# A change to a kernel

A Trainium2 kernel in raw Bass. Each change is traced through the code before it is run; then its result is given, and at the end why.

## The inputs

From the reference program:

~~~python
D_MODEL = 2048
BATCH = 1
SEQ = 512
DEPTH = 1
BLOCK = 128
ROPE_THETA = 10000.0
LN_EPS = 1e-5
A_HEADS = 16
A_KV_HEADS = 2
A_GROUP = A_HEADS // A_KV_HEADS
A_HEAD_DIM = 64
A_WINDOW = 128
A_WIDTH = A_HEADS * A_HEAD_DIM
A_KV_WIDTH = A_KV_HEADS * A_HEAD_DIM
B_PATTERNS = ((128, 1), (512, 4), (2048, 16))
B_N_GROUPS = len(B_PATTERNS)
B_HEADS_PER_GROUP = 4
B_HEAD_DIM = 128
B_GROUP_WIDTH = B_HEADS_PER_GROUP * B_HEAD_DIM
B_QKV_WIDTH = B_N_GROUPS * B_GROUP_WIDTH
B_OUT_WIDTH = B_GROUP_WIDTH
N_BRANCHES = 2
IN_SIZES = (A_WIDTH, A_KV_WIDTH, A_KV_WIDTH, A_WIDTH,
            B_QKV_WIDTH, B_QKV_WIDTH, B_QKV_WIDTH, B_OUT_WIDTH,
            D_MODEL, D_MODEL)
D_IN = sum(IN_SIZES)
IN_OFFSETS = tuple(int(o) for o in np.cumsum(IN_SIZES)[:-1])
DN_ALPHA = float((2 * DEPTH) ** 0.25)
DN_BETA = float((8 * DEPTH) ** -0.25)
kernel_name = "hybrid_swa_sink_dilated_gated_deepnorm"
_drawn_inputs = setup_inputs
def setup_inputs(seed: int = 0) -> dict:
    key = jax.random.key(seed)
    ks = jax.random.split(key, 10)
    x = jax.random.normal(ks[0], (BATCH, SEQ, D_MODEL), jnp.float32)
    positions = jnp.broadcast_to(jnp.arange(SEQ, dtype=jnp.int32)[None, :], (BATCH, SEQ))
    col_scale = np.concatenate([
        np.full((n,), DN_BETA if i in (2, 6) else 1.0, np.float32) for i, n in enumerate(IN_SIZES)])
    w_in = (jax.random.normal(ks[1], (DEPTH, D_MODEL, D_IN), jnp.float32)
            * (D_MODEL ** -0.5) * jnp.asarray(col_scale))
    b_gate = 0.01 * jax.random.normal(ks[2], (DEPTH, N_BRANCHES, D_MODEL), jnp.float32)
    sinks = 0.5 * jax.random.normal(ks[3], (DEPTH, A_HEADS), jnp.float32)
    w_pa = jax.random.normal(ks[4], (DEPTH, A_WIDTH, D_MODEL), jnp.float32) * (A_WIDTH ** -0.5) * DN_BETA
    w_pb = jax.random.normal(ks[5], (DEPTH, B_OUT_WIDTH, D_MODEL), jnp.float32) * (B_OUT_WIDTH ** -0.5) * DN_BETA
    w_out = jax.random.normal(ks[6], (DEPTH, D_MODEL, D_MODEL), jnp.float32) * (D_MODEL ** -0.5) * DN_BETA
    ln_g = 1.0 + 0.02 * jax.random.normal(ks[7], (DEPTH, D_MODEL), jnp.float32)
    ln_b = 0.02 * jax.random.normal(ks[8], (DEPTH, D_MODEL), jnp.float32)
    return {"x": x, "positions": positions, "w_in": w_in, "b_gate": b_gate, "sinks": sinks,
            "w_pa": w_pa, "w_pb": w_pb, "w_out": w_out, "ln_g": ln_g, "ln_b": ln_b}
def setup_inputs(seed=0):
    import zlib
    import numpy as np
    out = dict(_drawn_inputs(seed))
    spreads = {}
    factors = {'w_in': 3.684,
     'b_gate': 27.455,
     'sinks': 37.309,
     'w_pa': 5.534,
     'w_pb': 6.467,
     'w_out': 4.201,
     'ln_g': 7.989,
     'ln_b': 8.087}
    for name, (base, spread) in spreads.items():
        noise = np.random.default_rng([zlib.crc32(name.encode()), seed]).standard_normal(out[name].shape)
        drawn = base * np.exp(spread * noise) if base else spread * noise
        out[name] = __import__('jax').numpy.asarray(drawn.astype(out[name].dtype))
    for name, factor in factors.items():
        out[name] = (out[name] * factor).astype(out[name].dtype)
    return out
~~~

## The kernel

This version passes the check below. Parts that the changes do not touch are left out, as marked.

~~~python
from contextlib import ExitStack
import concourse.bass as bass
from concourse import mybir
F32 = mybir.dt.float32
F32R = mybir.dt.float32r
I32 = mybir.dt.int32
ALU = mybir.AluOpType
ACT = mybir.ActivationFunctionType
P = 128
SEQ = 512
D = 2048
NR = 4
KT = D // P
A_HEADS, A_KV, A_DH = 16, 2, 64
B_GROUPS, B_HEADS, B_DH = 3, 4, 128
A_WIDTH = A_HEADS * A_DH
KV_WIDTH = A_KV * A_DH
GW = B_HEADS * B_DH
QA = 0
KA = QA + A_WIDTH
GA = KA + 2 * KV_WIDTH
QB = GA + A_WIDTH
KB = QB + B_GROUPS * GW
VB = KB + B_GROUPS * GW
GB = VB + B_GROUPS * GW
MG = GB + GW
ALPHA = 2.0 ** 0.25
EPS = 1e-5
A_SCALE = A_DH ** -0.5
B_SCALE = B_DH ** -0.5
MASKED = -1.0e30
RING = 4
LOADS = 4
SLOT = 1024
PRO_JOBS = 12
A_ITERS, A_JOBS, A_UNITS = 4, 8, 8
B_JOBS, B_UNITS = 24, 4
M_ITERS, M_JOBS = 8, 12
O_ITERS, O_JOBS = 4, 8
AHEAD = 2
def job_a(i): return i * A_JOBS + PRO_JOBS
def job_b(h): return h * B_JOBS + (PRO_JOBS + A_ITERS * A_JOBS)
def job_m(n): return n * M_JOBS + (PRO_JOBS + A_ITERS * A_JOBS + B_HEADS * B_JOBS)
def job_o(n): return n * O_JOBS + (PRO_JOBS + A_ITERS * A_JOBS + B_HEADS * B_JOBS + M_ITERS * M_JOBS)
def fills_a(bank, i): return i
def fills_b(bank, h): return h * (3 if bank < 3 else 2) + fills_a(bank, A_ITERS)
def fills_m(bank, n): return n * 2 + fills_b(bank, B_HEADS)
def fills_o(bank, n): return n + fills_m(bank, M_ITERS)
def unit_a(i): return i * A_UNITS
def unit_b(h): return h * B_UNITS + A_ITERS * A_UNITS
def stages(starts, normalise, turn_probs, values):
    plan = {}
    for name, late in (("values", values), ("turn_probs", turn_probs), ("normalise", normalise), ("scores", 0)):
        for u, start in enumerate(starts):
            plan.setdefault(start + late, []).append((name, u))
    return plan
A_PLAN = stages([3 + u * 3 for u in range(A_UNITS)], 2, 3, 5)
B_PLAN = stages([1 + u * 5 for u in range(B_UNITS)], 3, 4, 7)
B_PLAN_MERGE = stages([u * 3 for u in range(B_UNITS)], 1, 2, 4)
def groups(spec, together=2):
    job = 0
    for g, (jobs, banks) in enumerate(spec):
        apart = jobs - together
        order = [(q, bank) for q in range(apart) for bank in banks]
        order += [(q, bank) for bank in banks for q in range(apart, jobs)]
        for n, (q, bank) in enumerate(order):
            released = n == 0 or order[n - 1][1] == banks[-1]
            yield job + q, g, q, bank, q == 0, q == jobs - 1, bank == banks[0], released
        job += jobs
A_BLOCKS = list(groups([(8, (0, 1, 2, 3))]))
B_BLOCKS = list(groups([(8, (0, 1, 2)), (8, (0, 1, 2, 3)), (8, (0, 1, 2, 3))]))
M_BLOCKS = list(groups([(4, (0, 1)), (4, (2, 3)), (2, (0, 1)), (2, (2, 3))], 1))
O_BLOCKS = list(groups([(8, (0, 1, 2, 3))], 1))
O_BLOCKS_LAST = list(groups([(8, (0, 1, 2, 3))], RING))
LN_SPLIT = 1408
def build(nc, xT, x, pos, w_in, gate_bias, sinks, w_pa, w_pb, w_out, ln_g, ln_b, rope_rows, mask_a_in, mask_b_in, out):
    with ExitStack() as ctx:
        base = (nc.sbuf_base + 63) // 64 * 64
        fence = ctx.enter_context(nc.sbuf_tensor("arena", [P, (nc.sbuf_usable_end - base - 64) // 4], F32))
        del fence
        top = [base]
        def at(name, offset, shape, dt=F32):
            return nc.alloc_sbuf_tensor_at(name, shape, dt, offset=offset)
        def sb(name, shape, dt=F32):
            n = 4
            for s in shape[1:]:
                n *= s
            where, top[0] = top[0], top[0] + (n + 31) // 32 * 32
            assert top[0] <= nc.sbuf_usable_end
            return at(name, where, shape, dt)
        def sem(name):
            return ctx.enter_context(nc.semaphore(name))
# ... lines 93 to 99 left out
        shared_at = top[0]
        q_b, k_b = sb("q_b", [P, B_GROUPS, SEQ]), sb("k_b", [P, B_GROUPS, SEQ])
# ... lines 102 to 106 left out
        q_a = at("q_a", branch_at, [P, 2, SEQ])
        gate_a = at("gate_a", branch_at + 4096, [P, 2, SEQ])
        v_hi_a, v_lo_a = (at(n, branch_at + where, [P, 4, A_KV, P], F32R)
                          for n, where in (("v_hi_a", 8192), ("v_lo_a", 12288)))
        mask_a = at("mask_a", branch_at + 16384, [P, 2 * P])
        probsT_lo = at("probsT_lo", branch_at + 17408, [P, 4, P], F32R)
        q_raw = at("q_raw", shared_at, [P, 2, SEQ])
        probs_a = at("probs_a", shared_at + 6144, [P, 2, 2, 2 * P + 3])
        q_split = at("q_split", og_at + 8 * 2048, [P, 4, SEQ], F32R)
        k_hi_a, k_lo_a = (at(n, og_at + 4 * 12 * SEQ + 8 * 2048 + where, [P, A_KV, SEQ], F32R)
                          for n, where in (("k_hi_a", 0), ("k_lo_a", 4096)))
        angle, turns = (at(n, shared_at + 2048 * k, [P, SEQ]) for k, n in enumerate(("angle", "turns")))
        rests = [at(f"rest{k}", where, [P, SEQ]) for k, where in
                 enumerate((shared_at + 2 * 2048, branch_at + 2048, branch_at + 4096, branch_at + 6144))]
        pos_row = at("pos_row", shared_at + 3 * 2048, [P, SEQ], I32)
        k_rot = at("k_rot", shared_at + 4 * 2048, [P, SEQ])
# ... lines 123 to 127 left out
        shifted = sb("shifted", [P, SEQ])
        tables_at = top[0]
        cos_a, sin_a, cos_b, sin_b = (sb(n, [P, SEQ]) for n in ("cos_a", "sin_a", "cos_b", "sin_b"))
# ... lines 131 to 141 left out
        acc = [ctx.enter_context(nc.psum_tensor(f"acc{b}", [P, SEQ], F32)) for b in range(4)]
        ps_scores = ctx.enter_context(nc.psum_tensor("ps_scores", [P, 2 * SEQ], F32))
        ps_turn = ctx.enter_context(nc.psum_tensor("ps_turn", [P, SEQ], F32))
        ps_out = ctx.enter_context(nc.psum_tensor("ps_out", [P, SEQ], F32))
        raw_in = [sem(f"raw_in{s}") for s in range(RING)]
        x_lo_done, kv_full, k_read = sem("x_lo_done"), sem("kv_full"), sem("k_read")
        hi_done, lo_done, slot_used = sem("hi_done"), sem("lo_done"), sem("slot_used")
        full, free = [sem(f"full{b}") for b in range(4)], [sem(f"free{b}") for b in range(4)]
        small_in, mask_b_in_sem, row_in, store = sem("small_in"), sem("mask_b_loaded"), sem("row_in"), sem("store")
        x_in = [sem(f"x_in{r}") for r in range(NR)]
        pos_in = sem("pos_in")
        ident_step, table_step, table_arg, table_done = sem("ident_step"), sem("table_step"), sem("table_arg"), sem("table_done")
        sink_step, sink_set = sem("sink_step"), sem("sink_set")
        rope_parts, rope_done = sem("rope_parts"), sem("rope_done")
        v_out, v_turned, v_hi_ready, v_a_ready = sem("v_out"), sem("v_turned"), sem("v_hi_ready"), sem("v_a_ready")
        q_out, q_read = sem("q_out"), sem("q_read")
        k_split, q_hi_done, q_ready = sem("k_split"), sem("q_hi_done"), sem("q_ready")
        sig_ready = sem("sig_ready")
        masked_ready = sem("masked_ready")
        scores_ready, rowmax_ready, negmax_ready = sem("scores_ready"), sem("rowmax_ready"), sem("negmax_ready")
        probs_ready, probsT_psum, probsT_ready = sem("probs_ready"), sem("probsT_psum"), sem("probsT_ready")
        probsT_rest, recip_ready, normalised = sem("probsT_rest"), sem("recip_ready"), sem("normalised")
# ... lines 164 to 176 left out
        out_v = out.rearrange("b (j r) d -> r (b j) d", r=NR)
        def by_block(t):
            return t.rearrange("p (b r j) -> p r b j", b=4, r=NR)
        def by_residue(t):
            return t.rearrange("p (r b j) -> p r b j", b=4, r=NR)
        def twice(t):
            return t.rearrange("p b v (c d) -> p (b v) c d", c=2)
        def turned_v():
            return ps_turn.rearrange("p (n d) -> p n d", d=A_DH).unsqueeze(2).to_broadcast([P, 8, 2, A_DH])
# ... lines 186 to 188 left out
            def job(n, first, off, pieces):
                slot = off % RING
                loads = reversed(list(pieces(raw[:, slot, :])))
                if not first:
                    sp.wait_ge(lo_done, n + (off - RING + 1 - PRO_JOBS + 4))
                for dst, src in loads:
                    sp.dma_start(dst, src).then_inc(raw_in[slot], 16)
            def wait_split(n):
                m, part = divmod(n, 3)
                if part == 0:
                    sp.wait_ge(lo_done, m + 1)
                else:
                    sp.wait_ge(x_lo_done, 2 * m + part)
            def halves(dst, src):
                return [(dst[h:h + P // 2], src[h:h + P // 2]) for h in (0, P // 2)]
            def load_a(i, q):
                def pieces(t):
                    for half, col in enumerate((QA, GA)):
                        for k in range(2):
                            c = 512 * half + 256 * k
                            src = w_in_v[:, 2 * q + k, col:col + A_WIDTH].rearrange("p (v c) -> p v c", v=A_KV)
                            yield (t[:, c:c + 256].rearrange("p (v c) -> p v c", v=A_KV), src[:, :, bass.ds(i * P, P)])
                return pieces
# ... lines 212 to 236 left out
            def load_o(n, q):
                return lambda t: [part for k in range(2)
                                  for part in halves(t[:, 512 * k:512 * k + 512], w_out_v[:, 2 * q + k, bass.ds(n * 512, 512)])]
# ... lines 240 to 260 left out
            def iter_a(i, done):
                for q in range(done, A_JOBS):
                    job(job_a(i), False, q, load_a(i, q))
            def iter_b(h, first):
                for k in range(B_JOBS):
                    job(job_b(h), False, k, load_b(h, k // 8, k % 8))
                    if first and k == 15:
                        sp.wait_ge(og_ready, 2 * A_ITERS)
                        sp.dma_start(mask_b[:], mask_b_in).then_inc(mask_b_in_sem, 16)
            def iter_m(n):
                for k in range(M_JOBS):
                    g, q = ((0, k) if k < 4 else (1, k - 4) if k < 8 else (2, k - 8) if k < 10 else (3, k - 10))
                    job(job_m(n), False, k, load_m(n, g, q))
# ... lines 274 to 306 left out
            def low(dst, slot, hi, n):
                pool.wait_ge(hi_done, n + 1)
                nc.gpsimd.tensor_tensor(dst, raw[:, slot, :], hi.bitcast(F32), ALU.subtract).then_inc(lo_done, 1)
# ... lines 310 to 322 left out
        def _(act):
            def high(n, off):
                s = off % RING
                act.wait_ge(raw_in[s], n * (16 * LOADS // RING) +
                            (16 * LOADS * (off // RING + 1) - 16 * (LOADS - 1) * PRO_JOBS // RING))
                act.wait_ge(slot_used, n + (off - 2 * RING - RING + 1))
                nc.scalar.activation(w_hi[:, s, :], raw[:, s, :], ACT.Copy).then_inc(hi_done, 1)
# ... lines 330 to 338 left out
            def exps_b(u, a):
                act.wait_ge(negmax_ready, a + 1)
                nc.scalar.activation(probs_b[:], probs_b[:], ACT.Exp, bias=negmax[:, u % 2, 0:1], scale=B_SCALE,
                                     accum_out=denom[:, u % 2, 0:1]).then_inc(probs_ready, 1)
            def probs_out(kind, u, a):
                act.wait_ge(probsT_psum, a + 1)
                if kind == "b" or u:
                    act.wait_ge(out_psum, a)
                c = 2 if kind == "a" and u < 2 else 0
                dst = (probsT_hi if kind == "a" else probsT)[:, c:4, :]
                src = ps_turn[:, c * P:4 * P].rearrange("p (c q) -> p c q", q=P)
                nc.scalar.activation(dst, src, ACT.Copy).then_inc(probsT_ready, 1)
            def attend(kind, plan, g, first_unit):
                for stage, u in plan.get(g, ()):
                    if stage == "scores":
                        (exps_a if kind == "a" else exps_b)(u, first_unit + u)
                    if stage == "turn_probs":
                        probs_out(kind, u, first_unit + u)
            for n in range(PRO_JOBS):
                m, part = divmod(n, 3)
                act.wait_ge(raw_in[n % RING], 16 * (n // RING + 1))
                k = 4 * m + 2 * (part - 1)
                dst = w_hi[:, m, :] if part == 0 else x_hi[:, k:k + 2, :].rearrange("p k c -> p (k c)")
                nc.scalar.activation(dst, raw[:, n % RING, :], ACT.Copy).then_inc(hi_done, 1)
            for off in range(AHEAD):
                high(job_a(0), off)
            def sines(k):
                table, col = ((cos_a, None), (sin_a, 3), (cos_b, None), (sin_b, 1))[k]
                act.wait_ge(table_arg, k + 1)
                scale = 1.0 if col is None else rope_col[:, col:col + 1]
                nc.scalar.activation(table[:], rests[k][:], ACT.Sin, scale=scale).then_inc(table_done, 1)
            def iter_a(i, with_attention):
                for g, (job, _, _, bank, _, last, opens, _) in enumerate(A_BLOCKS):
                    if opens:
                        high(job_a(i), job + AHEAD)
                    if with_attention:
                        attend("a", A_PLAN, g, unit_a(i - 1))
                    if not with_attention and g == 2:
                        act.wait_ge(kv_full, 2)
                        nc.scalar.activation(by_block(vT_a[:]), by_residue(ps_out[:]), ACT.Copy).then_inc(v_out, 1)
                    if not with_attention and g in (13, 21):
                        for k in (0, 1) if g == 13 else (2, 3):
                            sines(k)
                    if not with_attention and g == 10:
                        act.wait_ge(v_turned, 1)
                        nc.scalar.activation(twice(v_hi_a), turned_v(), ACT.Copy).then_inc(v_hi_ready, 1)
                    if last and bank < 2:
                        act.wait_ge(full[bank], fills_a(bank, i) + 1)
                        if with_attention:
                            act.wait_ge(q_read, i * 2 + (bank - 1))
                        elif bank == 0:
                            act.wait_ge(table_done, 4)
                        nc.scalar.activation(q_raw[:, bank, :], acc[bank][:], ACT.Copy).then_inc(q_out, 1)
                        act.wait_ge(q_out, i * 2 + (bank + 1))
                        act.sem_inc(free[bank], 1)
                    if last and bank >= 2:
                        act.wait_ge(full[bank], fills_a(bank, i) + 1)
                        if not with_attention and bank == 2:
                            act.wait_ge(table_done, 4)
                        if with_attention and bank == 2:
                            act.wait_ge(og_ready, i * 2)
                        nc.scalar.activation(by_block(gate_a[:, bank - 2, :]), by_residue(acc[bank][:]), ACT.Sigmoid)\
                            .then_inc(sig_ready, 1)
            def iter_b(h, first):
                for g, (job, group, _, bank, _, last, opens, _) in enumerate(B_BLOCKS):
                    if opens:
                        high(job_b(h), job + AHEAD)
                    if first:
                        attend("a", A_PLAN, g, unit_a(A_ITERS - 1))
                    else:
                        attend("b", B_PLAN, g, unit_b(h - 1))
                    if last and group == 1 and bank == 3:
                        act.wait_ge(full[3], fills_b(3, h) + 1)
                        act.wait_ge(og_ready, h + 2 * A_ITERS)
                        nc.scalar.activation(gate_b[:], acc[3][:], ACT.Sigmoid).then_inc(sig_ready, 1)
                    if last and group == 2:
                        act.wait_ge(full[bank], fills_b(bank, h) + (3 if bank < 3 else 2))
                        act.wait_ge(out_psum, unit_b(h))
                        nc.scalar.activation(v_b[:, bank, :], acc[bank][:, 0:384], ACT.Copy).then_inc(free[bank], 1)
            def iter_m(n, first, last_iter):
                for g, (job, group, _, bank, _, last, opens, _) in enumerate(M_BLOCKS):
                    if opens:
                        high(job_m(n), job + AHEAD)
                    if first:
                        attend("b", B_PLAN_MERGE, g, unit_b(B_HEADS - 1))
                    if last and group < 2:
                        act.wait_ge(full[bank], fills_m(bank, n) + 1)
                        if not first and bank % 2 == 0:
                            act.wait_ge(merged_ready, n * 2)
                        part, t = (part_a, part_b)[group], bank % 2
                        nc.scalar.activation(part[:, t, :], acc[bank][:], ACT.Sigmoid,
                                             bias=gbias[:, bass.ds(n * 2 + (KT * group + t), 1)]).then_inc(merge_sig, 1)
                    if last_iter and group == 2 and job == 8 and bank == 1:
                        merged_high(0, 4, 12)
                        merged_high(4, 8, 12)
                    if last_iter and group == 2 and job == 9 and bank == 1:
                        merged_high(8, 12, 12)
                        merged_high(12, 14, 14)
            def merged_high(lo, hi, ready):
                act.wait_ge(merged_ready, ready)
                act.wait_ge(full[3], fills_m(3, M_ITERS - 1) + 1)
                nc.scalar.activation(x_hi[:, lo:hi, :], merged[:, lo:hi, :], ACT.Copy).then_inc(merged_hi_ready, 1)
            def iter_o(n, last_iter):
                for g, (job, _, _, bank, _, last, opens, _) in enumerate(O_BLOCKS):
                    if opens and not (last_iter and job + AHEAD >= O_JOBS):
                        high(job_o(n), job + AHEAD)
# ... lines 445 to 466 left out
        def _(dve):
            step = [0]
            def chain(instruction):
                step[0] += 1
                instruction.then_inc(table_step, 1)
                dve.wait_ge(table_step, step[0])
# ... lines 473 to 478 left out
            def reduce_angle(dst, src, unit, offset):
                chain(nc.vector.tensor_scalar(turns[:], src, 1.0 / (two_pi * unit), offset, ALU.mult, ALU.add))
                chain(nc.vector.tensor_scalar(turns[:], turns[:], magic, -magic, ALU.add, ALU.add))
                for k, c in enumerate((c1, c2, c3)):
                    chain(nc.vector.scalar_tensor_tensor(dst, turns[:], -c * unit, src if k == 0 else dst,
                                                         ALU.mult, ALU.add))
            def x_low(e):
                n = 3 * (e // 2) + 1 + e % 2
                dve.wait_ge(hi_done, n + 1)
                lo, hi = (t[:, 2 * e:2 * e + 2, :].rearrange("p k c -> p (k c)") for t in (x_lo, x_hi))
                nc.vector.tensor_tensor(lo, raw[:, n % RING, :], hi.bitcast(F32), ALU.subtract).then_inc(x_lo_done, 1)
# ... lines 490 to 500 left out
                nc.vector.tensor_scalar(rest[:], rest[:], pi, None, ALU.min).then_inc(table_arg, 1)
            dve.wait_ge(small_in, 48)
            nc.vector.tensor_scalar(sink_pair[:, :, 0], sink_row[:], 1.0 / A_SCALE, None, ALU.mult).then_inc(sink_step, 1)
            nc.vector.tensor_scalar(sink_pair[:, :, 1], sink_row[:], -1.0, None, ALU.mult).then_inc(sink_step, 1)
            dve.wait_ge(sink_step, 2)
            dve.wait_ge(table_done, 2)
            def rope(dst, src, src_full, src_free, filled, done, parts_done, half, cos, sin):
                dve.wait_ge(src_full, filled)
                dve.wait_ge(rope_done, done)
                to_order, from_order = (by_block, by_residue) if half == 32 else (lambda t: t, lambda t: t)
                nc.vector.tensor_tensor(to_order(dst), from_order(src[:]), from_order(cos[:]), ALU.mult)\
                    .then_inc(rope_parts, 1)
                parts = P // half
                for k in range(parts):
                    to, frm = slice(half * k, half * (k + 1)), slice(half * (k ^ 1), half * ((k ^ 1) + 1))
                    last = nc.vector.tensor_tensor(to_order(shifted[to, :]), from_order(src[frm, :]),
                                                   from_order(sin[frm, :]), ALU.mult)
                    last.then_inc(src_free if k == parts - 1 else rope_parts, 1)
                dve.wait_ge(rope_parts, parts_done)
                dve.wait_ge(src_free, filled)
                nc.vector.tensor_tensor(dst, dst, shifted[:], ALU.add).then_inc(rope_done, 1)
            parts_a, parts_b = 4, 2
            def mask_max_a(u, a):
                b, j = divmod(u, 2)
                lo = P if b == 0 else 0
                dve.wait_ge(scores_ready, a + 1)
                if u >= 2:
                    dve.wait_ge(probsT_psum, a - 1)
                nc.vector.tensor_copy(probs_a[:, j, :, 2 * P:2 * P + 1], probs_a[:, j, :, 2 * P + 1:2 * P + 2])
                masked = probs_a[:, j, :, lo:2 * P]
                nc.vector.tensor_tensor(masked, ps_scores[:].rearrange("p (h k) -> p h k", h=2)[:, :, lo:2 * P],
                                        mask_a[:, lo:2 * P].unsqueeze(1).to_broadcast([P, 2, 2 * P - lo]), ALU.add)\
                    .then_inc(masked_ready, 1)
                dve.wait_ge(masked_ready, a + 1)
                nc.vector.tensor_reduce(rowmax[:, j, :], masked, mybir.AxisListType.X, ALU.max).then_inc(rowmax_ready, 1)
                dve.wait_ge(rowmax_ready, a + 1)
                nc.vector.scalar_tensor_tensor(negmax[:, j, :], rowmax[:, j, :], -A_SCALE, probs_a[:, j, :, 2 * P + 2],
                                               ALU.mult, ALU.min).then_inc(negmax_ready, 1)
            def mask_max_b(u, a):
                dve.wait_ge(scores_ready, a + 1)
                dve.wait_ge(probsT_psum, a)
                nc.vector.tensor_tensor(probs_b[:, 0:SEQ], ps_scores[:, 0:SEQ], mask_b[:, u * SEQ:(u + 1) * SEQ], ALU.add)
                nc.vector.tensor_tensor(probs_b[:, SEQ:SEQ + 2 * P], ps_scores[:, SEQ:SEQ + 2 * P],
                                        mask_b[:, NR * SEQ:NR * SEQ + 2 * P], ALU.add).then_inc(masked_ready, 1)
                dve.wait_ge(masked_ready, a + 1)
                nc.vector.tensor_reduce(rowmax[:, u % 2, 0:1], probs_b[:], mybir.AxisListType.X, ALU.max)\
                    .then_inc(rowmax_ready, 1)
                dve.wait_ge(rowmax_ready, a + 1)
                nc.vector.tensor_scalar(negmax[:, u % 2, 0:1], rowmax[:, u % 2, 0:1], -B_SCALE, None, ALU.mult)\
                    .then_inc(negmax_ready, 1)
# ... lines 551 to 574 left out
            def split_gated(kind, gated, tile, done):
                hi, lo = (t[:, bass.ds(tile, 1), :].rearrange("p t s -> p (t s)") for t in (og_hi, og_lo))
                if kind == "a":
                    hi, lo, gated = by_residue(hi), by_residue(lo), by_block(gated)
                nc.vector.tensor_copy(hi, gated).then_inc(og_hi_ready, 1)
                dve.wait_ge(og_hi_ready, done + 1)
                nc.vector.tensor_tensor(lo, gated, hi.bitcast(F32), ALU.subtract).then_inc(og_ready, 1)
# ... lines 582 to 598 left out
            def attend(kind, plan, g, first_unit, i):
                if kind == "a" and g == 0:
                    nc.vector.tensor_copy(probs_a[:, :, :, 2 * P + 1:2 * P + 3].rearrange("p j v c -> p (j v) c"),
                                          sink_pair[:, bass.ds(i * 4, 4), :]).then_inc(sink_set, 1)
                    dve.wait_ge(sink_set, i + 1)
                if kind == "b" and g == 0:
                    dve.wait_ge(mask_b_in_sem, 16)
                for stage, u in plan.get(g, ()):
                    a = first_unit + u
                    if stage == "scores":
                        (mask_max_a if kind == "a" else mask_max_b)(u, a)
                    elif stage == "normalise":
                        normalise(kind, u, a)
                    elif stage == "turn_probs":
                        probs_rest(kind, u, a)
                    elif stage == "values":
                        gate_out(kind, u, a, i)
            def gate(dst, src, bank, done):
                dve.wait_ge(sig_ready, done + 1)
                nc.vector.tensor_tensor(dst, src, dst, ALU.mult).then_inc(free[bank], 1)
            dve.wait_ge(v_hi_ready, 1)
            nc.vector.tensor_tensor(twice(v_lo_a), turned_v(), twice(v_hi_a).bitcast(F32), ALU.subtract).then_inc(v_a_ready, 1)
            rope(k_rot[:], ps_scores[:, 0:SEQ], kv_full, k_read, 1, 0, parts_a, 32, cos_a, sin_a)
            dve.wait_ge(rope_done, 1)
            half = [slice(A_DH * hh, A_DH * hh + A_DH) for hh in range(2)]
            for kv in range(A_KV):
                for hh in range(2):
                    nc.vector.tensor_copy(k_hi_a[half[hh], kv, :], k_rot[half[kv], :]).then_inc(k_split, 1)
            dve.wait_ge(k_split, 4)
            for kv in range(A_KV):
                for hh in range(2):
                    nc.vector.tensor_tensor(k_lo_a[half[hh], kv, :], k_rot[half[kv], :],
                                            k_hi_a[half[kv], kv, :].bitcast(F32), ALU.subtract).then_inc(k_split, 1)
            def split_q(j, done):
                dve.wait_ge(rope_done, done + 2 + j)
                for hh in range(2):
                    nc.vector.tensor_copy(q_split[half[hh], 2 * j + hh, :], q_a[half[hh], j, :]).then_inc(q_hi_done, 1)
                dve.wait_ge(q_hi_done, done * 2 + (2 * j + 2))
                for hh in range(2):
                    nc.vector.tensor_tensor(q_split[half[1 - hh], 2 * j + hh, :], q_a[half[hh], j, :],
                                            q_split[half[hh], 2 * j + hh, :].bitcast(F32), ALU.subtract).then_inc(q_ready, 1)
            def iter_a(i, with_attention):
                for g, (job, _, _, bank, _, last, opens, _) in enumerate(A_BLOCKS):
                    if with_attention:
                        attend("a", A_PLAN, g, unit_a(i - 1), i - 1)
                    if last and bank == 0:
                        rope_q(i, 0)
                    if last and bank >= 2:
                        gate(by_block(gate_a[:, bank - 2, :]), by_residue(acc[bank][:]), bank, i * 2 + (bank - 2))
                    if last and bank == 2:
                        if with_attention:
                            dve.wait_ge(scores_ready, unit_a(i))
                        split_q(0, i * 2)
                    if last and bank == 3:
                        rope_q(i, 1)
                        split_q(1, i * 2)
            def rope_q(i, j):
                rope(q_a[:, j, :], q_raw[:, j, :], q_out, q_read, i * 2 + (j + 1), i * 2 + (1 + j),
                     i * (2 * parts_a) + parts_a * (j + 2), 32, cos_a, sin_a)
            all_a = parts_a * (1 + 2 * A_ITERS)
            def iter_b(h, first):
                for g, (job, group, _, bank, _, last, opens, _) in enumerate(B_BLOCKS):
                    if first:
                        attend("a", A_PLAN, g, unit_a(A_ITERS - 1), A_ITERS - 1)
                    else:
                        attend("b", B_PLAN, g, unit_b(h - 1), h - 1)
                    if last and group < 2 and bank < 3:
                        if not first and group == 0 and bank == 0:
                            dve.wait_ge(scores_ready, unit_b(h))
                        tile = h * (6 * parts_b) + (all_a + parts_b * (3 * group + bank + 1))
                        rope((q_b, k_b)[group][:, bank, :], acc[bank], full[bank], free[bank], fills_b(bank, h) + (group + 1),
                             h * 6 + (1 + 2 * A_ITERS + 3 * group + bank), tile, 64, cos_b, sin_b)
                    if last and group == 1 and bank == 3:
                        gate(gate_b[:], acc[3][:], 3, h + 2 * A_ITERS)
            def iter_m(n, first):
                for g, (job, group, _, bank, _, last, opens, _) in enumerate(M_BLOCKS):
                    if first:
                        attend("b", B_PLAN_MERGE, g, unit_b(B_HEADS - 1), B_HEADS - 1)
                    if last and group < 2:
                        dve.wait_ge(merge_sig, n * 4 + (2 * group + bank % 2 + 1))
                        dve.sem_inc(free[bank], 1)
                    if last and group >= 2:
                        t = bank % 2
                        part = (part_a, part_b)[group - 2]
                        dve.wait_ge(full[bank], fills_m(bank, n) + 2)
                        nc.vector.tensor_tensor(part[:, t, :], acc[bank][:], part[:, t, :], ALU.mult)\
                            .then_inc(free[bank], 1)
                        if group == 3:
                            dve.wait_ge(free[bank], fills_m(bank, n) + 2)
                            dve.wait_ge(free[t], fills_m(t, n) + 2)
                            nc.vector.tensor_tensor(merged[:, bass.ds(n * 2 + t, 1), :].rearrange("p k c -> p (k c)"),
                                                    part_a[:, t, :], part_b[:, t, :], ALU.add).then_inc(merged_ready, 1)
                    if isinstance(n, int) and n == M_ITERS - 1 and group == 3 and job == 10 and bank == 3:
                        for c in range(3):
                            merged_low(4 * c, 4 * c + 4, c + 1)
                        merged_low(12, 14, 4)
            def merged_low(lo, hi, ready):
                dve.wait_ge(merged_hi_ready, ready)
                nc.vector.tensor_tensor(x_lo[:, lo:hi, :], merged[:, lo:hi, :], x_hi[:, lo:hi, :].bitcast(F32),
                                        ALU.subtract).then_inc(merged_lo_ready, 1)
# ... lines 699 to 753 left out
        def _(pe):
# ... lines 755 to 767 left out
            def x_moving(k):
                return x_hi[:, k, :], x_lo[:, k, :]
            def scores_a(u):
                b, j = divmod(u, 2)
                lo = P if b == 0 else 0
                keys = slice((b - 1) * P + lo, (b + 1) * P)
                for hh in range(2):
                    for k in (k_hi_a, k_lo_a):
                        last = nc.tensor.matmul(ps_scores[:, hh * SEQ + lo:hh * SEQ + 2 * P],
                                                q_split[:, 2 * j + hh, b * P:b * P + P], k[:, j, keys],
                                                start=k is k_hi_a, stop=k is k_lo_a)
                last.then_inc(scores_ready, 1)
            def scores_b(u):
                q = slice(u * P, u * P + P)
                nc.tensor.matmul(ps_scores[:, 0:SEQ], q_b[:, 0, q], k_b[:, 0, :], start=True, stop=True)
                nc.tensor.matmul(ps_scores[:, SEQ:SEQ + P], q_b[:, 1, q], k_b[:, 1, q], start=True, stop=True)
                nc.tensor.matmul(ps_scores[:, SEQ + P:SEQ + 2 * P], q_b[:, 2, q], k_b[:, 2, q], start=True, stop=True)\
                    .then_inc(scores_ready, 1)
            def attend(kind, plan, g, first_unit, i):
                for stage, u in plan.get(g, ()):
                    a = first_unit + u
                    if stage == "scores":
                        if kind == "a":
                            if u < 2:
                                pe.wait_ge(q_ready, i * 4 + (2 * u + 2))
                            if u:
                                pe.wait_ge(negmax_ready, a)
                            scores_a(u)
                        else:
                            if u == 0:
                                pe.wait_ge(rope_done, i * 6 + (2 * A_ITERS + 1 + 6))
                            pe.wait_ge(negmax_ready, a)
                            pe.wait_ge(probsT_rest, a)
                            scores_b(u)
                    elif stage == "turn_probs":
                        pe.wait_ge(normalised, a + 1)
                        if kind == "b" or u:
                            pe.wait_ge(probsT_ready, a)
                            pe.wait_ge(probsT_rest, a)
                        if kind == "a":
                            b, j = divmod(u, 2)
                            for hh in range(2):
                                for kb in ((1,) if b == 0 else (0, 1)):
                                    c = (2 * kb + hh) * P
                                    last = nc.tensor.transpose(ps_turn[:, c:c + P], probs_a[:, j, hh, kb * P:kb * P + P],
                                                               ident[:])
                        else:
                            for c in range(6):
                                dst = ps_turn[:, c * P:c * P + P] if c < 4 else ps_scores[:, (c + 2) * P:(c + 3) * P]
                                last = nc.tensor.transpose(dst, probs_b[:, c * P:c * P + P], ident[:])
                        last.then_inc(probsT_psum, 1)
                    elif stage == "values":
                        pe.wait_ge(probsT_ready, a + 1)
                        pe.wait_ge(probsT_rest, a + 1)
                        if kind == "b" or u:
                            pe.wait_ge(out_gated, a)
                        if kind == "a":
                            b, j = divmod(u, 2)
                            kbs = (1,) if b == 0 else (0, 1)
                            for kb in kbs:
                                for n, (v, p) in enumerate(((v_hi_a, probsT_hi), (v_hi_a, probsT_lo), (v_lo_a, probsT_hi))):
                                    last = nc.tensor.matmul(ps_out[:, 0:2 * P], v[:, b - 1 + kb, j, :],
                                                            p[:, 2 * kb:2 * kb + 2, :].rearrange("p c q -> p (c q)"),
                                                            start=kb == kbs[0] and n == 0, stop=kb == 1 and n == 2)
                        else:
                            if u == 0:
                                for bank in range(4):
                                    pe.wait_ge(free[bank], fills_b(bank, i + 1))
                            for c in range(6):
                                tile, grp = (c, 0) if c < 4 else (u, c - 3)
                                last = nc.tensor.matmul(ps_out[:, 0:P], v_b[:, tile, grp * P:grp * P + P], probsT[:, c, :],
                                                        start=c == 0, stop=c == 5)
                        last.then_inc(out_psum, 1)
# ... lines 841 to 851 left out
            def ready(n, off):
                pe.wait_ge(lo_done, n + (off + 1 - PRO_JOBS + 4))
# ... lines 854 to 873 left out
            def iter_b(h, first_iter):
                for g, (job, group, q, bank, first, last, opens, released) in enumerate(B_BLOCKS):
                    if first_iter:
                        attend("a", A_PLAN, g, unit_a(A_ITERS - 1), A_ITERS - 1)
                    else:
                        attend("b", B_PLAN, g, unit_b(h - 1), h - 1)
                    if opens:
                        ready(job_b(h), job)
                    if first:
                        pe.wait_ge(free[bank], fills_b(bank, h) + (group - (1 if bank == 3 else 0)))
                    s = job % RING
                    pairs = []
                    for k in range(2):
                        if group == 2:
                            c, r = slice(384 * k, 384 * k + 384), slice(bank * P, bank * P + P)
                            kk = 2 * q + k
                            pairs.append((x_hi[:, kk, r], x_lo[:, kk, r], w_hi[:, s, c], w_lo[:, s, c]))
                        else:
                            c = (384, 512)[group] * k + bank * P
                            pairs.append((w_hi[:, s, c:c + P], w_lo[:, s, c:c + P], *x_moving(2 * q + k)))
                    products(acc[bank], full[bank], pairs, 384 if group == 2 else SEQ, first, last, released)
            def iter_m(n, first_iter):
                for g, (job, group, q, bank, first, last, opens, released) in enumerate(M_BLOCKS):
                    if first_iter:
                        attend("b", B_PLAN_MERGE, g, unit_b(B_HEADS - 1), B_HEADS - 1)
                    if opens:
                        ready(job_m(n), job)
                    if first:
                        pe.wait_ge(free[bank], fills_m(bank, n) + group // 2)
                        if first_iter and bank % 2 == 0 and group >= 2:
                            pe.wait_ge(og_ready, (8, 12)[group - 2])
                    s, t = job % RING, bank % 2
                    pairs = []
                    for k in range(4 if group < 3 else 2):
                        c = slice(256 * k + P * t, 256 * k + P * t + P)
                        if group < 2:
                            moving = x_moving(4 * q + k)
                        else:
                            e = 4 * q + k if group == 2 else 8 + 2 * q + k
                            moving = og_hi[:, e, :], og_lo[:, e, :]
                        pairs.append((w_hi[:, s, c], w_lo[:, s, c], *moving))
                    products(acc[bank], full[bank], pairs, SEQ, first, last, released)
# ... lines 916 to 928 left out
            pe.wait_ge(v_a_ready, 1)
            pe.wait_ge(k_split, 8)
            with pe.Fori(1, A_ITERS) as i:
                iter_a(i, True)
# ... lines 933 to 942 left out
def kernel(x, positions, w_in, b_gate, sinks, w_pa, w_pb, w_out, ln_g, ln_b):
    import numpy as np
    import concourse.bacc as bacc
    from concourse.bass_utils import run_bass_kernel_spmd
    x, positions, w_in, b_gate, sinks, w_pa, w_pb, w_out, ln_g, ln_b = (
        np.asarray(a) for a in (x, positions, w_in, b_gate, sinks, w_pa, w_pb, w_out, ln_g, ln_b))
    t = (4 * np.arange(P)[None, :] + np.arange(NR)[:, None]).reshape(-1)
    p = np.arange(P)
    rope_rows = np.stack([10000.0 ** (-(p % 64) / 64.0), np.where(p < 64, 1.0, -1.0),
                          10000.0 ** (-(p % 32) / 32.0), np.where(p % 64 < 32, 1.0, -1.0)], axis=1).astype(np.float32)
    in_block = (4 * np.arange(32)[None, :] + np.arange(NR)[:, None]).reshape(-1)
    dist = in_block[:, None] - np.concatenate([in_block - P, in_block])[None, :]
    mask_a = np.where((dist >= 0) & (dist < 128), 0.0, MASKED).astype(np.float32)
    far = t.reshape(NR, P)[:, :, None] - t[None, None, :]
    near = np.where((far >= 0) & (far <= 128), 0.0, MASKED).transpose(1, 0, 2).reshape(P, NR * SEQ)
    step = p[:, None] - p[None, :]
# ... lines 959 to 972 left out
    args = [nc.dram_tensor(n, a.shape, mybir.dt.from_np(a.dtype), kind="ExternalInput").ap() for n, a in arrays.items()]
    out = nc.dram_tensor("out", (1, SEQ, D), F32, kind="ExternalOutput").ap()
# ... lines 975 to 978 left out
~~~

## The check

Each version is built for the chip and then run in the instruction-level simulator with its race detector on. The run must end, and the outputs must be finite and agree with the reference within bounds. A version can fail by a data race, a semaphore race, a deadlock, NaN or inf, wrong values, a read of memory that it has not written, or a refusal by the build. The simulator fills memory that was never written with NaN and refuses most reads of bytes that still belong to an earlier tile.

## Change 1, to the kernel above

~~~diff
--- before.py
+++ after.py
@@ -46,6 +46,8 @@
 def fills_b(bank, h): return h * (3 if bank < 3 else 2) + fills_a(bank, A_ITERS)
 def fills_m(bank, n): return n * 2 + fills_b(bank, B_HEADS)
 def fills_o(bank, n): return n + fills_m(bank, M_ITERS)
+def ropes_a(i, tile): return i * 2 + (1 + tile)
+def ropes_b(h, tile): return h * 6 + (1 + 2 * A_ITERS + tile)
 def unit_a(i): return i * A_UNITS
 def unit_b(h): return h * B_UNITS + A_ITERS * A_UNITS
 def stages(starts, normalise, turn_probs, values):
@@ -54,7 +56,7 @@
         for u, start in enumerate(starts):
             plan.setdefault(start + late, []).append((name, u))
     return plan
-A_PLAN = stages([3 + u * 3 for u in range(A_UNITS)], 2, 3, 5)
+A_PLAN = stages([2 + u * 3 for u in range(A_UNITS)], 2, 3, 5)
 B_PLAN = stages([1 + u * 5 for u in range(B_UNITS)], 3, 4, 7)
 B_PLAN_MERGE = stages([u * 3 for u in range(B_UNITS)], 1, 2, 4)
 def groups(spec, together=2):
@@ -110,7 +112,6 @@
                           for n, where in (("v_hi_a", 8192), ("v_lo_a", 12288)))
         mask_a = at("mask_a", branch_at + 16384, [P, 2 * P])
         probsT_lo = at("probsT_lo", branch_at + 17408, [P, 4, P], F32R)
-        q_raw = at("q_raw", shared_at, [P, 2, SEQ])
         probs_a = at("probs_a", shared_at + 6144, [P, 2, 2, 2 * P + 3])
         q_split = at("q_split", og_at + 8 * 2048, [P, 4, SEQ], F32R)
         k_hi_a, k_lo_a = (at(n, og_at + 4 * 12 * SEQ + 8 * 2048 + where, [P, A_KV, SEQ], F32R)
@@ -152,9 +153,8 @@
         pos_in = sem("pos_in")
         ident_step, table_step, table_arg, table_done = sem("ident_step"), sem("table_step"), sem("table_arg"), sem("table_done")
         sink_step, sink_set = sem("sink_step"), sem("sink_set")
-        rope_parts, rope_done = sem("rope_parts"), sem("rope_done")
+        swapped, rope_parts, rope_done = sem("swapped"), sem("rope_parts"), sem("rope_done")
         v_out, v_turned, v_hi_ready, v_a_ready = sem("v_out"), sem("v_turned"), sem("v_hi_ready"), sem("v_a_ready")
-        q_out, q_read = sem("q_out"), sem("q_read")
         k_split, q_hi_done, q_ready = sem("k_split"), sem("q_hi_done"), sem("q_ready")
         sig_ready = sem("sig_ready")
         masked_ready = sem("masked_ready")
@@ -362,6 +362,13 @@
                 nc.scalar.activation(dst, raw[:, n % RING, :], ACT.Copy).then_inc(hi_done, 1)
             for off in range(AHEAD):
                 high(job_a(0), off)
+            def swap_halves(src, half, done):
+                if not (isinstance(done, int) and done == 0):
+                    act.wait_ge(rope_done, done)
+                for k in range(P // half):
+                    last = nc.scalar.activation(shifted[half * k:half * (k + 1), :],
+                                                src[half * (k ^ 1):half * ((k ^ 1) + 1), :], ACT.Copy)
+                last.then_inc(swapped, 1)
             def sines(k):
                 table, col = ((cos_a, None), (sin_a, 3), (cos_b, None), (sin_b, 1))[k]
                 act.wait_ge(table_arg, k + 1)
@@ -376,6 +383,7 @@
                     if not with_attention and g == 2:
                         act.wait_ge(kv_full, 2)
                         nc.scalar.activation(by_block(vT_a[:]), by_residue(ps_out[:]), ACT.Copy).then_inc(v_out, 1)
+                        swap_halves(ps_scores[:, 0:SEQ], 32, 0)
                     if not with_attention and g in (13, 21):
                         for k in (0, 1) if g == 13 else (2, 3):
                             sines(k)
@@ -384,13 +392,7 @@
                         nc.scalar.activation(twice(v_hi_a), turned_v(), ACT.Copy).then_inc(v_hi_ready, 1)
                     if last and bank < 2:
                         act.wait_ge(full[bank], fills_a(bank, i) + 1)
-                        if with_attention:
-                            act.wait_ge(q_read, i * 2 + (bank - 1))
-                        elif bank == 0:
-                            act.wait_ge(table_done, 4)
-                        nc.scalar.activation(q_raw[:, bank, :], acc[bank][:], ACT.Copy).then_inc(q_out, 1)
-                        act.wait_ge(q_out, i * 2 + (bank + 1))
-                        act.sem_inc(free[bank], 1)
+                        swap_halves(acc[bank][:], 32, ropes_a(i, bank))
                     if last and bank >= 2:
                         act.wait_ge(full[bank], fills_a(bank, i) + 1)
                         if not with_attention and bank == 2:
@@ -407,6 +409,9 @@
                         attend("a", A_PLAN, g, unit_a(A_ITERS - 1))
                     else:
                         attend("b", B_PLAN, g, unit_b(h - 1))
+                    if last and group < 2 and bank < 3:
+                        act.wait_ge(full[bank], fills_b(bank, h) + (group + 1))
+                        swap_halves(acc[bank][:], 64, ropes_b(h, 3 * group + bank))
                     if last and group == 1 and bank == 3:
                         act.wait_ge(full[3], fills_b(3, h) + 1)
                         act.wait_ge(og_ready, h + 2 * A_ITERS)
@@ -504,22 +509,15 @@
             nc.vector.tensor_scalar(sink_pair[:, :, 1], sink_row[:], -1.0, None, ALU.mult).then_inc(sink_step, 1)
             dve.wait_ge(sink_step, 2)
             dve.wait_ge(table_done, 2)
-            def rope(dst, src, src_full, src_free, filled, done, parts_done, half, cos, sin):
+            def rope(dst, src, src_full, src_free, filled, done, branch, cos, sin):
+                to_order, from_order = (by_block, by_residue) if branch == "a" else (lambda t: t, lambda t: t)
                 dve.wait_ge(src_full, filled)
-                dve.wait_ge(rope_done, done)
-                to_order, from_order = (by_block, by_residue) if half == 32 else (lambda t: t, lambda t: t)
-                nc.vector.tensor_tensor(to_order(dst), from_order(src[:]), from_order(cos[:]), ALU.mult)\
-                    .then_inc(rope_parts, 1)
-                parts = P // half
-                for k in range(parts):
-                    to, frm = slice(half * k, half * (k + 1)), slice(half * (k ^ 1), half * ((k ^ 1) + 1))
-                    last = nc.vector.tensor_tensor(to_order(shifted[to, :]), from_order(src[frm, :]),
-                                                   from_order(sin[frm, :]), ALU.mult)
-                    last.then_inc(src_free if k == parts - 1 else rope_parts, 1)
-                dve.wait_ge(rope_parts, parts_done)
+                nc.vector.tensor_tensor(to_order(dst), from_order(src), from_order(cos[:]), ALU.mult).then_inc(rope_parts, 1)
+                dve.wait_ge(swapped, done + 1)
+                nc.vector.tensor_tensor(shifted[:], shifted[:], sin[:], ALU.mult).then_inc(src_free, 1)
+                dve.wait_ge(rope_parts, done + 1)
                 dve.wait_ge(src_free, filled)
-                nc.vector.tensor_tensor(dst, dst, shifted[:], ALU.add).then_inc(rope_done, 1)
-            parts_a, parts_b = 4, 2
+                nc.vector.tensor_tensor(to_order(dst), to_order(dst), from_order(shifted[:]), ALU.add).then_inc(rope_done, 1)
             def mask_max_a(u, a):
                 b, j = divmod(u, 2)
                 lo = P if b == 0 else 0
@@ -618,7 +616,7 @@
                 nc.vector.tensor_tensor(dst, src, dst, ALU.mult).then_inc(free[bank], 1)
             dve.wait_ge(v_hi_ready, 1)
             nc.vector.tensor_tensor(twice(v_lo_a), turned_v(), twice(v_hi_a).bitcast(F32), ALU.subtract).then_inc(v_a_ready, 1)
-            rope(k_rot[:], ps_scores[:, 0:SEQ], kv_full, k_read, 1, 0, parts_a, 32, cos_a, sin_a)
+            rope(k_rot[:], ps_scores[:, 0:SEQ], kv_full, k_read, 1, 0, "a", cos_a, sin_a)
             dve.wait_ge(rope_done, 1)
             half = [slice(A_DH * hh, A_DH * hh + A_DH) for hh in range(2)]
             for kv in range(A_KV):
@@ -643,19 +641,17 @@
                         attend("a", A_PLAN, g, unit_a(i - 1), i - 1)
                     if last and bank == 0:
                         rope_q(i, 0)
+                        if with_attention:
+                            dve.wait_ge(scores_ready, unit_a(i))
+                        split_q(0, i * 2)
+                    if last and bank == 2:
+                        rope_q(i, 1)
                     if last and bank >= 2:
                         gate(by_block(gate_a[:, bank - 2, :]), by_residue(acc[bank][:]), bank, i * 2 + (bank - 2))
                     if last and bank == 2:
-                        if with_attention:
-                            dve.wait_ge(scores_ready, unit_a(i))
-                        split_q(0, i * 2)
-                    if last and bank == 3:
-                        rope_q(i, 1)
                         split_q(1, i * 2)
             def rope_q(i, j):
-                rope(q_a[:, j, :], q_raw[:, j, :], q_out, q_read, i * 2 + (j + 1), i * 2 + (1 + j),
-                     i * (2 * parts_a) + parts_a * (j + 2), 32, cos_a, sin_a)
-            all_a = parts_a * (1 + 2 * A_ITERS)
+                rope(q_a[:, j, :], acc[j][:], full[j], free[j], fills_a(j, i) + 1, ropes_a(i, j), "a", cos_a, sin_a)
             def iter_b(h, first):
                 for g, (job, group, _, bank, _, last, opens, _) in enumerate(B_BLOCKS):
                     if first:
@@ -665,9 +661,8 @@
                     if last and group < 2 and bank < 3:
                         if not first and group == 0 and bank == 0:
                             dve.wait_ge(scores_ready, unit_b(h))
-                        tile = h * (6 * parts_b) + (all_a + parts_b * (3 * group + bank + 1))
-                        rope((q_b, k_b)[group][:, bank, :], acc[bank], full[bank], free[bank], fills_b(bank, h) + (group + 1),
-                             h * 6 + (1 + 2 * A_ITERS + 3 * group + bank), tile, 64, cos_b, sin_b)
+                        rope((q_b, k_b)[group][:, bank, :], acc[bank][:], full[bank], free[bank],
+                             fills_b(bank, h) + (group + 1), ropes_b(h, 3 * group + bank), "b", cos_b, sin_b)
                     if last and group == 1 and bank == 3:
                         gate(gate_b[:], acc[3][:], 3, h + 2 * A_ITERS)
             def iter_m(n, first):
@@ -795,7 +790,7 @@
                             scores_a(u)
                         else:
                             if u == 0:
-                                pe.wait_ge(rope_done, i * 6 + (2 * A_ITERS + 1 + 6))
+                                pe.wait_ge(rope_done, ropes_b(i, 6))
                             pe.wait_ge(negmax_ready, a)
                             pe.wait_ge(probsT_rest, a)
                             scores_b(u)
@@ -948,8 +943,8 @@
         np.asarray(a) for a in (x, positions, w_in, b_gate, sinks, w_pa, w_pb, w_out, ln_g, ln_b))
     t = (4 * np.arange(P)[None, :] + np.arange(NR)[:, None]).reshape(-1)
     p = np.arange(P)
-    rope_rows = np.stack([10000.0 ** (-(p % 64) / 64.0), np.where(p < 64, 1.0, -1.0),
-                          10000.0 ** (-(p % 32) / 32.0), np.where(p % 64 < 32, 1.0, -1.0)], axis=1).astype(np.float32)
+    rope_rows = np.stack([10000.0 ** (-(p % 64) / 64.0), np.where(p < 64, -1.0, 1.0),
+                          10000.0 ** (-(p % 32) / 32.0), np.where(p % 64 < 32, -1.0, 1.0)], axis=1).astype(np.float32)
     in_block = (4 * np.arange(32)[None, :] + np.arange(NR)[:, None]).reshape(-1)
     dist = in_block[:, None] - np.concatenate([in_block - P, in_block])[None, :]
     mask_a = np.where((dist >= 0) & (dist < 128), 0.0, MASKED).astype(np.float32)
~~~

### Trace

1. The hunks, in order.
- `ropes_a`, `ropes_b` name the old rope counts.
- `A_PLAN` starts move from `3 + u * 3` to `2 + u * 3`.
- `q_raw`, `q_out`, `q_read` go; `swapped` comes.
- ScalarE gains `swap_halves`, which writes `shifted` from `ps_scores` or `acc[bank]`. It is called at g == 2 of the first A iteration, at bank < 2 closes in A, and at groups 0 and 1, bank < 3 in B.
- VectorE `rope` multiplies `shifted` by `sin` in place and reads `acc` directly for A.
- `iter_a` on VectorE moves `split_q(0)`, `rope_q(i, 1)`, `split_q(1)`.
- PE waits on `ropes_b(i, 6)`. The sine signs flip on the host.

2. Values. The old form was shifted[to] = src[frm]·sin[frm], with `frm` the partner half. The new form is shifted[to] = src[partner]·sin[to]. The sign column was +1 on p < 64 and indexed by `frm`; it is now -1 there and indexed by `to`. For to in the lower half the old sign was that of the upper half, -1; the new is -1. The frequency column repeats with period 64 or 32, so magnitudes agree. In A, p % 64 < 32 gives the same result. The sine scale column carries the sign, so this closes.

3. Ordering of columns. For A the old `shifted` was written in block order; now `swap_halves` copies in residue order and `sin[:]` is in residue order. The final add uses `to_order(dst)` and `from_order(shifted[:])`. `by_block` gives p r b j of dst, `by_residue` gives p r b j of the source, so both operands agree. dst is read and written through the same view, element by element. `k_rot[:]` and `q_a[:, j, :]` are 2-D P by 512, which `rearrange` accepts.

4. Counts of `rope_done` and `swapped`. K rope: done = 0, filled 1. It waits `swapped >= 1`, `rope_parts >= 1`, `k_read >= 1`. Then ropes_a(0,0) = 1, ropes_a(0,1) = 2, ropes_a(3,1) = 8; ropes_b(0,0) = 9, ropes_b(0,5) = 14, ropes_b(1,0) = 15, ropes_b(3,5) = 32. One each per rope, contiguous. PE waited on `i * 6 + 15`; ropes_b(i, 6) = 6i + 15, the same. `rope` dropped `dve.wait_ge(rope_done, done)`. Does anything need it? `shifted` is now written by ScalarE after `rope_done >= done`, and VectorE waits on `swapped >= done + 1`, which carries that order.

5. Do the ScalarE calls follow the same order as the ropes? A: bank 0 then bank 1, and VectorE ropes at bank 0 then at bank 2. B: groups 0 and 1, banks 0, 1, 2. Order matches.

6. First-trip timing of `swap_halves` for K: it reads `ps_scores[:, 0:SEQ]` after `kv_full >= 2`. VectorE's rope waits `kv_full >= 1` for the same source. The V projection is in `ps_out` and K in `ps_scores`; `products` signals for `kv_full` are left out. If K is filled first at 1, then 2 covers K. Can ScalarE and VectorE read `ps_scores` bank 0 together? VectorE's cos product on the bank waits on `kv_full >= 1`, then proceeds without waiting for `swapped`. The PSUM page of the Trainium skill says any two different engines on the same bank and quadrant at once raise a collision, reads against reads included. So is there an order?

7. For K: VectorE reaches `rope(k_rot...)` only after `dve.wait_ge(v_hi_ready, 1)`, which ScalarE increments at g == 10, after the swap at g == 2 in its strict FIFO queue. The `v_hi_ready` ACTIVATE follows the four swap ACTIVATEs, so the K case is ordered in practice.

8. For Q in A: ScalarE waits `full[0] >= fills_a(0, i) + 1` and `rope_done >= 2i + 1`, then reads `acc[0]`. VectorE waits `full[0]` at the same value, then reads `acc[0]` by the cos product, before `dve.wait_ge(swapped, done + 1)`. Nothing orders the two reads; both start on `full[0]`. The same stands in B: `acc[bank]` read by `swap_halves` and by the cos product after the same `full[bank]` value. On the chip that is a bank conflict under the skill's rule. Did the passing code have a like pair? There `q_raw` was the only ACT read of `acc[0]`; gates waited on `sig_ready` before reading `acc[bank]`; `dve.sem_inc(free[bank], 1)` in `iter_m` had no read beside the sigmoid. The passing code took care to put a wait between every pair of engines on a bank.

9. Is read against read reported by the check? The listed race class names "a PSUM bank conflict among them". A conflict needs two accesses nothing orders. The pair in step 8 qualifies as such: in B, tile 0 of h, ScalarE waits `rope_done` of the previous tile, which VectorE has incremented before coming to this cos product, so both are released together. In A with j = 0, i = 0, `rope_done >= 1` is already met.

10. Other overlaps: the freeing of the bank. `src_free` is incremented by the sin multiply, which waits `swapped`, hence the swap read is over; the cos read is earlier on VectorE. For A, `free[0]` reaches `fills_a(0, i) + 1` and the final add waits on it. PE's refill is then safe from the swap. Does the increment cover the cos product's completion? The VectorE queue is FIFO, which covers it.

11. `shifted` reuse: ScalarE waits `rope_done >= done` after the final add read. Fine. `isinstance(done, int)` with done = 0 skips the wait only for K. `shifted` sits in its own `sb` slot before `tables_at`, so no alias; whether earlier prologue code uses it is left out.

12. `split_q` motions. `split_q(0)` waits `rope_done >= 2i + 2` after its own rope, and `scores_ready >= unit_a(i)` before overwriting `q_split`. With starts 2..23 the last scores, u = 7, stand at plan g 23. The order closes bank 0 at g 25 (18 + 8 blocks: bank 0 at 24, 25; bank 1 at 26, 27; bank 2 at 28, 29; bank 3 at 30, 31). PE issues scores at 23 before block 25, so the wait is met. u = 7 values come at 28; turn_probs at 26. ScalarE's swap at g = 25 waits on `full[0]` and then `rope_done`, with no cycle. `rope_q(i, 1)` at bank 2 closes (g = 29) waits `swapped` issued at g = 27; met.

13. The deadlock question: ScalarE at g = 27 waits `rope_done >= 2i + 2`, from VectorE at g = 25, whose `scores_ready >= unit_a(i)` comes after the rope. VectorE at g = 26 needs `probsT_psum` from PE at 26, which needs `normalised` from VectorE at 25. No loop. With the old `table_done` wait gone for bank 0, tables live apart from `shifted`, and sines run earlier on ScalarE; VectorE waits only `table_done >= 2` before cos_a use, and for cos_b, FIFO on ScalarE plus `swapped` later covers sines at g = 21.

14. Partition rules: a 32-partition ACTIVATE crossing quadrants has one input, and starts are 0, 32, 64, 96. The in-place `shifted` multiply starts both inputs at partition 0.

15. Weighing. Values, counts, slot order and waits close. What stays open is `acc[bank]`, read by ScalarE in `swap_halves` and by VectorE in the cos product with only `full[bank]` before both. The two streams can overlap on bank and quadrant on every tile of A and B; no later wait orders them. The forecast is a PSUM bank conflict, with the reservation that two reads may go unreported.

Verdict before the run: it fails with a data race (chance of passing: 36 in 100).

### Result

The version failed with a data race.

~~~text
PsumBankConflict: PSUM bank conflict (core 0): Activation READ(acc0) and the earlier DVE READ(acc0) both use PSUM bank 0, partitions 32-63, and nothing orders them: the earlier instruction is DVE instruction #65 and engine Activation is only synchronized with DVE instructions through #56.
Prior Instruction I-2746 : DVE TensorTensor wait:S[full0]>=1 out=[dt.float32@q_a_65_set:[[1024, 128], [32, 4], [128, 4], [1, 32]]] in=[dt.float32@acc0_set:[[512, 128], [1, 512]], dt.float32@cos_a_88_set:[[512, 128], [1, 512]]] op=AluOpType.mult  update:S[rope_parts]++1
Current Instruction I-1713 : ACT Activation wait:S[rope_done]>=1 out=[dt.float32@shifted_87_set:[[512, 32], [1, 512]]] in=[dt.float32@acc0_set+16384:[[512, 32], [1, 512]], 0, 1, 0] func=ActivationFunctionType.Copy 
~~~

## Trying a fix

Step 8 found this fault: DVE instruction #65, the cos product, waits only for `full0` at 1, and the Activation read of `acc0`, behind `rope_done` at 1, knows DVE only through #56. Waiting for `swapped` before the cos product orders every A and B tile, and K.

~~~diff
--- before.py
+++ after.py
@@ -513,6 +513,6 @@
                 to_order, from_order = (by_block, by_residue) if branch == "a" else (lambda t: t, lambda t: t)
                 dve.wait_ge(src_full, filled)
+                dve.wait_ge(swapped, done + 1)
                 nc.vector.tensor_tensor(to_order(dst), from_order(src), from_order(cos[:]), ALU.mult).then_inc(rope_parts, 1)
-                dve.wait_ge(swapped, done + 1)
                 nc.vector.tensor_tensor(shifted[:], shifted[:], sin[:], ALU.mult).then_inc(src_free, 1)
                 dve.wait_ge(rope_parts, done + 1)
~~~

The last swap ACTIVATE increments `swapped`, so all four or two reads of the bank end before the cos product starts. The count `done + 1` stays. No new cycle arises: `swap_halves` needs only `full[bank]` and the previous rope, and neither depends on this cos product. The next fill waits for `free`, raised after both reads. What remains is a later fault that the first one hid, in the moved `split_q` calls or the left-out lines; that seems unlikely. Chance of passing: 87 in 100.

The patched version passed the check.

The run confirms that the patch cures the fault: in this check the moved wait orders the two reads, and no hidden fault showed; the patched version was not run on a chip. It gives up only the overlap of the ScalarE copies with the cos product, and the copies and that product read the same quadrants of one bank, so they must not overlap. For A, that the next fill waits for `free` rests on PE's `iter_a`, which is left out. K was already ordered by `v_hi_ready`, so there the move adds nothing. No other printed place needs mending.

## Why change 1 failed

The deciding rule is the one on the Trainium skill's PSUM page that step 6 cites: two engines on one bank and quadrant at once collide, reads against reads included. Before the change, each rope multiply on `acc` in B ran on VectorE, and A's roped source was `q_raw` in SBUF. Overlapping reads by ScalarE and VectorE were measured on trn2 to mostly return wrong data, so a chip is exposed too.

The trace in hindsight. The forecast was right, and step 8 decided it. The result settles the doubt of steps 9 and 15: read against read is reported.

Step 8 is false in "`q_raw` was the only ACT read of `acc[0]`": `iter_b` also copies `acc[bank]` to `v_b`, and `iter_m` takes its sigmoid. Step 12 is false in "18 + 8 blocks": with 8 jobs, 2 together and 4 banks it is 24 + 8; the closing positions given there are right. Step 9 quotes "a PSUM bank conflict among them", words that the check as printed does not contain; it lists a data race and names no bank conflict, so whether a bank conflict counts as a data race was open until the run.

Steps 6, 8, 10, 12 and 13 rested partly on left-out lines (`products`, PE's `iter_a`, the rest of the O stage, `normalise`, `probs_rest`).

To carry over. When a change lets two engines access one PSUM bank and quadrant, be it only to read, look for an order between the two accesses, by a wait of one on the other, through a chain of waits, or by a wait on a later compute instruction of the other's engine as K had. A shared wait on the matmul's `full` semaphore releases both together and orders neither.
